# A change to a kernel

A Trainium2 kernel in raw Bass. Each change is traced through the code before it is run; then its result is given, and at the end why.

## The inputs

From the reference program:

~~~python
D_MODEL = 2048
BATCH = 1
SEQ = 256
DEPTH = 1
ALPHA = (2.0 * DEPTH) ** 0.25
BETA = (8.0 * DEPTH) ** -0.25
LN_EPS = 1e-5
RMS_EPS = 1e-6
HG_DK = 128
HG_DV = 128
HG_HEADS = D_MODEL // 128
HG_WIDTH = HG_HEADS * HG_DK
HG_CHUNK = 64
AT_DH = 128
AT_HEADS = D_MODEL // 128
AT_WIDTH = AT_HEADS * AT_DH
KV_RANK = D_MODEL // 8
IDX_HEADS = 16
IDX_DIM = 128
TOPK_MAX = 256
Q_BLOCK = 128
REL_BUCKETS = 32
REL_MAX_DIST = 128
MEM_LEN = 256
MEM_HEADS = 4
MEM_DH = D_MODEL // MEM_HEADS
PEER_HEADS = 8
PEER_NKEYS = 128
PEER_N = PEER_NKEYS * PEER_NKEYS
PEER_DKEY = 256
PEER_TOPK = 16
PEER_BLOCK = 128
IN_SIZES = (HG_WIDTH, HG_WIDTH, HG_WIDTH, HG_WIDTH, AT_WIDTH, KV_RANK, IDX_HEADS * IDX_DIM, IDX_DIM, IDX_HEADS, D_MODEL, D_MODEL)
IN_COLS = sum(IN_SIZES)
kernel_name = 'hgrn2_dsa_peer_gated_hybrid'
_drawn_inputs = setup_inputs
def setup_inputs(seed: int = 0) -> dict:
    key = jax.random.key(seed)
    ks = jax.random.split(key, 32)
    L, D = DEPTH, D_MODEL
    nrm = lambda k, shape, s: jax.random.normal(k, shape, jnp.float32) * s
    return {
        'x': nrm(ks[0], (BATCH, SEQ, D), 1.0),
        'mem': nrm(ks[1], (BATCH, MEM_LEN, D), 1.0),
        'w_in': nrm(ks[2], (L, D, IN_COLS), D ** -0.5),
        'lb_logits': nrm(ks[3], (L + 1, HG_WIDTH), 0.1),
        'hg_norm_g': 1.0 + nrm(ks[4], (L, HG_WIDTH), 0.02),
        'kv_norm_g': 1.0 + nrm(ks[5], (L, KV_RANK), 0.02),
        'ik_norm_g': 1.0 + nrm(ks[6], (L, IDX_DIM), 0.02),
        'ik_norm_b': nrm(ks[7], (L, IDX_DIM), 0.02),
        'w_uk': nrm(ks[8], (L, AT_HEADS, KV_RANK, AT_DH), KV_RANK ** -0.5),
        'w_uv': nrm(ks[9], (L, AT_HEADS, KV_RANK, AT_DH), KV_RANK ** -0.5 * BETA),
        'rel_bias': nrm(ks[10], (REL_BUCKETS, AT_HEADS), 0.5),
        'w_branch_a': nrm(ks[11], (L, HG_WIDTH, D), HG_WIDTH ** -0.5 * BETA),
        'w_branch_b': nrm(ks[12], (L, AT_WIDTH, D), AT_WIDTH ** -0.5 * BETA),
        'w_mix_out': nrm(ks[13], (L, D, D), D ** -0.5 * BETA),
        'ln1_g': 1.0 + nrm(ks[14], (L, D), 0.02),
        'ln1_b': nrm(ks[15], (L, D), 0.02),
        'w_cq': nrm(ks[16], (L, D, D), D ** -0.5),
        'w_ck': nrm(ks[17], (L, D, D), D ** -0.5),
        'w_cv': nrm(ks[18], (L, D, D), D ** -0.5 * BETA),
        'w_co': nrm(ks[19], (L, D, D), D ** -0.5 * BETA),
        'ln2_g': 1.0 + nrm(ks[20], (L, D), 0.02),
        'ln2_b': nrm(ks[21], (L, D), 0.02),
        'w_pq': nrm(ks[22], (L, D, PEER_HEADS * PEER_DKEY), D ** -0.5),
        'peer_keys': nrm(ks[23], (L, PEER_HEADS, 2, PEER_NKEYS, PEER_DKEY // 2), (PEER_DKEY // 2) ** -0.5),
        'peer_u': nrm(ks[24], (L, PEER_N, D), D ** -0.5),
        'peer_v': nrm(ks[25], (L, PEER_N, D), BETA),
        'ln3_g': 1.0 + nrm(ks[26], (L, D), 0.02),
        'ln3_b': nrm(ks[27], (L, D), 0.02),
    }
def setup_inputs(seed=0):
    import zlib
    import numpy as np
    out = dict(_drawn_inputs(seed))
    spreads = {}
    factors = {'hg_norm_g': 5.447,
     'kv_norm_g': 8.0,
     'ik_norm_g': 5.139,
     'ik_norm_b': 6.561,
     'ln3_g': 2.897,
     'ln3_b': 2.826}
    for name, (base, spread) in spreads.items():
        noise = np.random.default_rng([zlib.crc32(name.encode()), seed]).standard_normal(out[name].shape)
        drawn = base * np.exp(spread * noise) if base else spread * noise
        out[name] = jnp.asarray(drawn.astype(out[name].dtype))
    for name, factor in factors.items():
        out[name] = (out[name] * factor).astype(out[name].dtype)
    return out
~~~

## The kernel

This version passes the check below. Parts that the changes do not touch are left out, as marked.

~~~python
import math
from contextlib import ExitStack
import numpy as np
import concourse.bass as bass
from concourse import mybir
F32 = mybir.dt.float32
U32 = mybir.dt.uint32
ALU = mybir.AluOpType
ACT = mybir.ActivationFunctionType
AX = mybir.AxisListType
P = 128
D = 2048
SEQ = 256
TB = SEQ // P
KT = D // P
UN = 256
UPM = D // UN
DEPTH = 1
ALPHA = (2.0 * DEPTH) ** 0.25
# ... lines 20 to 23 left out
CHUNK = 64
# ... lines 25 to 30 left out
MEM_HEADS = 4
MEM_DH = D // MEM_HEADS
PEER_HEADS = 8
NKEYS = 128
PK = 16
NE = PEER_HEADS * PK
BATCH = 4
BATCHES = NE // BATCH
# ... lines 39 to 46 stand in the diff
C_CKV = 5 * D
C_IQ = C_CKV + 256
C_IK = C_IQ + D
# ... lines 50 to 67 left out
PLACE = {(tb, u): tb * UNITS + n for tb in range(TB) for n, u in enumerate(units_of(tb))}
LOADS = len(PLACE)
def stored_at(u):
    for first, kinds, end in ((U_HG, 4, U_CK), (U_GA, 2, U_AQ), (U_AQ, 2, U_WB)):
# ... lines 72 to 75 left out
def steps_in_order():
    order = []
    for tb in range(TB):
# ... lines 79 to 88 left out
        order += [(tb, name, j) for name in ("CQ", "CO") for j in range(4)]
        order += [(tb, "PQ", 0), (tb, "SC", 0), (tb, "PQ", 1)]
        for k in range(2, PEER_HEADS):
            order += [(tb, "PQ", k), (tb, "SC", k - 1)]
# ... lines 93 to 106 stand in the diff
    return 4 // (tb + 1)
K_ID, K_MEAN, K_AMASK, K_RESET, K_CAUS, K_IOTA = 0, 128, 256, 384, 896, 1280
K_ALPHA = 1296
# ... lines 110 to 130 left out
        self.eng, self.sem, self.k = eng, sem, 0
    def link(self, ins):
        ins.then_inc(self.sem, 1)
        self.k += 1
        self.eng.wait_ge(self.sem, self.k)
def trunk_layer(nc, x_tok, x_cols, mem_cols, units, const, hits, rel_bias, lb_logits, hg_norm, ln2_cols, kv_g, ik_g, ik_b,
# ... lines 137 to 139 left out
    with ExitStack() as ctx:
        def sem(name):
            return ctx.enter_context(nc.semaphore(name))
        SIZE = 53200
        arena = ctx.enter_context(nc.sbuf_tensor("arena", [P, SIZE], F32))
        top = [0]
        def take(n):
            top[0] += n
            assert top[0] <= SIZE, top[0]
            return arena[:, top[0] - n:top[0]]
        def inside(region, at, n):
# ... lines 151 to 157 stand in the diff
        scores = take(D)
        picks = take(512)
        ckv_t = take(512)
# ... lines 161 to 164 left out
        gates = [take(NE) for _ in range(TB)]
# ... lines 166 to 168 left out
        i16f = take(32)
        top_s = take(PK)
        pos = take(PK).bitcast(U32)
# ... lines 172 to 180 stand in the diff
        mix_t = oc_t = keys_t = R_M
        ob_t = R_B
        states = H1
        mem_t = inside(rows_area, 0, 4096)
# ... lines 185 to 193 stand in the diff
        ckv, ikw, cn = (inside(R_B, 256 * n, 256) for n in range(3))
        row_kv, row_ikg, row_ikb = inside(R_B, 768, 256), inside(R_B, 1024, 128), inside(R_B, 1152, 128)
        iq = inside(S, 0, 2048)
# ... lines 197 to 210 left out
        diag = inside(S, 0, 4 * P)
        sc2, cand, eq = inside(picks, 0, 256), inside(picks, 256, 256), picks
        ident, mean_m = inside(C, K_ID, P), inside(C, K_MEAN, P)
# ... lines 214 to 219 left out
        mv, mv3 = inside(small, 104, 2), inside(small, 106, 2)
        m8 = inside(small, 108, 8)
        nmax, esum, rec = (inside(small, 116 + 4 * n, 4) for n in range(3))
        eps_ln, eps_rms = inside(small, 128, 1), inside(small, 129, 1)
        rs, rs3 = inside(small, 130, 1), inside(small, 131, 1)
# ... lines 225 to 227 left out
        g8 = inside(small, 176, 8)
        PS = ctx.enter_context(nc.psum_tensor("PS", [P, 8, 512], F32))
        PJ = [PS[:, b, :] for b in range(4)]
        B = [PS[:, 4 + b, :] for b in range(4)]
# ... lines 232 to 242 left out
        proj_done = sem("proj_done")
        evac_done = sem("evac_done")
# ... lines 245 to 262 left out
        ss_done, mv_done, rn_done, cn_done, cn_ps, cn_sb, eps_set, rb_ps, rb_sb = (
            sem(n) for n in ("ss_done", "mv_done", "rn_done", "cn_done", "cn_ps", "cn_sb", "eps_set", "rb_ps", "rb_sb"))
        lbe_done, lbd_done = sem("lbe_done"), sem("lbd_done")
        sidx_ps, relu_sb, acc_done, sel_done = (sem(n) for n in ("sidx_ps", "relu_sb", "acc_done", "sel_done"))
        mixa_done, mixb_done = sem("mixa_done"), sem("mixb_done")
        kv_ps, kv_sb, lg_ps, lg_rd, bias_rd, p_exp, p_ready, pt_ps, pt_sb, ob_ps, ob_sb = (
            sem(n) for n in ("kv_ps", "kv_sb", "lg_ps", "lg_rd", "bias_rd", "p_exp", "p_ready", "pt_ps", "pt_sb", "ob_ps", "ob_sb"))
        z_done, lnv_done, lnr_done, h_done, tr_ps, tr_sb = (
            sem(n) for n in ("z_done", "lnv_done", "lnr_done", "h_done", "tr_ps", "tr_sb"))
        unit_var, ts_ps, ts_sb, tv_sb = (sem(n) for n in ("unit_var", "ts_ps", "ts_sb", "tv_sb"))
        h_final = sem("h_final")
# ... lines 274 to 282 stand in the diff
        @block.sync
        def _(sp):
            def load_unit(tb, u):
                p = PLACE[tb, u]
                if p >= RING:
                    sp.wait_ge(proj_done, p - RING + 1)
                sp.dma_start(W[p % RING], units[stored_at(u)]).then_inc(w_landed[p % RING], 16)
# ... lines 290 to 300 left out
            def load_kept(m):
# ... lines 302 to 305 left out
                there = kv_head[m % 2]
# ... lines 307 to 309 left out
            for n in range(PIECES):
                ks = slice(n * KT // PIECES, (n + 1) * KT // PIECES)
                cols = slice(n * 4096 // PIECES, (n + 1) * 4096 // PIECES)
                sp.dma_start(xt.rearrange("p (k t) -> p k t", k=KT)[:, ks, :], x_block[:, ks, 0:P]).then_inc(x_in[n], 16)
                sp.dma_start(W[0][:, cols], units[U_CKV][:, cols]).then_inc(w_landed[0] if n == PIECES - 1 else w0_in[n], 16)
            for tb in range(TB):
                for u in units_of(tb):
# ... lines 317 to 350 left out
                    if tb == 1 and u == U_MIX + 5:
                        sp.wait_ge(kept_out, 48)
                        for m in range(2):
                            load_kept(m)
                    if tb == 1 and u == U_CQ + 4:
                        sp.wait_ge(h_done, 2)
                        sp.dma_start(ln_g[1], ln_rows[2].partition_broadcast(P)).then_inc(ln_in[1], 16)
                        sp.dma_start(ln_b[1], ln_rows[3].partition_broadcast(P)).then_inc(ln_in[1], 16)
                    if tb == 1 and u in (U_CQ + 6, U_CO):
# ... lines 360 to 367 stand in the diff
                for c in range(4):
                    sp.wait_ge(fin_done, 4 * tb + c + 1)
                    sp.dma_start(out[tb][:, c * 512:(c + 1) * 512], done[:, c * 512:(c + 1) * 512]).then_inc(out_done, 16)
            sp.wait_ge(out_done, 16 * 4 * TB)
        @block.gpsimd
        def _(pool):
            nc.gpsimd.memset(eps_ln, LN_EPS).then_inc(eps_set, 1)
# ... lines 375 to 389 left out
            for n in range(2):
# ... lines 391 to 396 left out
                if n == 0:
                    pool.wait_ge(evac_done, evacuated(0, "CV", UPM - 1))
                    for b in range(2):
                        pool.dma_start(vc_scratch.rearrange("p (m b x) -> p b m x", m=MEM_HEADS, b=2)[:, b],
# ... lines 401 to 437 stand in the diff
            def unit(tb, u, step, at, rows, act_t, width=P, halves=(0, 1), ks=range(KT), inputs=None, cols=UN):
                p, s = PLACE[tb, u], STEP[step]
                w, bank = W[p % RING], PJ[s % 4]
                parts = 2 if not rows or width > P else 1
                for n in [n for n in halves if n < parts]:
                    if n == 0 and ks[0] == 0:
                        if p:
                            pe.wait_ge(w_landed[p % RING], 16 * (p // RING + 1))
# ... lines 446 to 628 left out
            def trunk(tb):
# ... lines 630 to 716 left out
                last = MEM_HEADS - 1
# ... lines 718 to 736 left out
                for k in range(2, PEER_HEADS):
                    queries(tb, k)
                    key_scores(tb, k - 1)
# ... lines 740 to 756 stand in the diff
            fn = nc.scalar.activation
            def mark(ins, s, value):
                ins.then_inc(s, 1)
# ... lines 760 to 775 stand in the diff
                act.wait_ge(proj_done, computed(tb, U_IK))
                bank = bank_of(tb, "S0", 0)
                chain.link(fn(ckv, bank[:, 0:256], ACT.Copy))
# ... lines 779 to 805 left out
            def hg_body(tb, j):
# ... lines 807 to 809 left out
                act.wait_ge(proj_done, computed(tb, u + 1))
                if old:
                    act.wait_ge(f_ready, q)
                elif tb:
                    act.wait_ge(h_final, 1)
# ... lines 815 to 817 left out
                act.wait_ge(proj_done, computed(tb, u + 3))
# ... lines 819 to 826 stand in the diff
                evacuate(tb, "I", j, a_v, bank_of(tb, "I", j))
# ... lines 828 to 830 left out
                else:
                    if tb == 0:
# ... lines 833 to 840 stand in the diff
                bank = bank_of(tb, "G", j)
                mark(fn(a_sg, bank, ACT.Sigmoid), gate_rd, q + 1)
                evacuate(tb, "G", j, a_gr, bank)
                act.wait_ge(f_ready, q + 1)
# ... lines 845 to 859 stand in the diff
                if g >= 2:
                    act.wait_ge(acc_done, g_all - 1)
                mark(fn(relu[g % 2], B[2 + g % 2], ACT.Relu, scale=IDX_DIM ** -0.5), relu_sb, g_all + 1)
            def index_queries(tb, j):
                act.wait_ge(proj_done, computed(tb, U_IQ + 2 * j + 1))
# ... lines 865 to 879 left out
            def exps(tb, g):
# ... lines 881 to 883 left out
                for h in range(n):
                    cols = lg[:, h * width:(h + 1) * width]
# ... lines 886 to 911 left out
            def sparse_body(tb, j):
# ... lines 913 to 920 left out
                for n in range(2):
# ... lines 922 to 926 left out
                        gate_out(1, j)
# ... lines 928 to 934 stand in the diff
                n = tb * 8 + which * 4 + j
# ... lines 936 to 965 left out
            def turned_scaled(tb, q):
                act.wait_ge(ts_ps, 4 * tb + q + 1)
                for k in range(4):
                    f = 4 * q + k
                    ins = fn(h_t[:, f * P:(f + 1) * P], B[q][:, k * P:(k + 1) * P], ACT.Identity,
                             scale=ln2_g[:, f:f + 1], bias=ln2_b[:, f:f + 1])
                ins.then_inc(ts_sb, 1)
            def queries_out(tb, k):
                act.wait_ge(proj_done, computed(tb, U_PQ + k))
                if k >= 2:
                    act.wait_ge(tops_rd, PEER_HEADS * tb + k - 1)
                evacuate(tb, "PQ", k, qp[k % 2], bank_of(tb, "PQ", k)[:, 0:256])
# ... lines 978 to 993 stand in the diff
# ... lines 994 to 1003 left out
                else:
# ... lines 1005 to 1018 stand in the diff
                        act.wait_ge(proj_done, computed(tb, U_GA + 4 * j + 2 * n + 1))
# ... lines 1020 to 1025 left out
                        else:
                            if j >= 2:
                                act.wait_ge(mixa_done, 4 * tb + j - 1)
# ... lines 1029 to 1036 stand in the diff
                    sparse_body(tb, j)
                for g in range(3 * (tb + 1), 4 * (tb + 1)):
                    kv_out(tb, g)
# ... lines 1040 to 1058 stand in the diff
                        act.wait_ge(proj_done, computed(0, U_CV + j))
# ... lines 1060 to 1066 left out
                for m in range(MEM_HEADS):
                    if m:
                        cross_exps(tb, m - 1)
                        cross_turned(tb, m - 1)
# ... lines 1071 to 1088 stand in the diff
                act.wait_ge(ln2c_in, 16)
# ... lines 1090 to 1093 left out
                queries_out(tb, 1)
# ... lines 1095 to 1131 stand in the diff
        @block.vector
        def _(dve):
            chain = Chain(dve, dve_chain)
            v = nc.vector
            link = chain.link
            def mark(ins, s, value):
                ins.then_inc(s, 1)
# ... lines 1139 to 1170 stand in the diff
                link(v.match_replace(rest, vals[:, 0:8], src, TAKEN))
                link(v.max(vals[:, 8:16], rest))
                link(v.max_index(idx[:, 8:16], vals[:, 8:16], rest))
            def choose(tb, k):
                dve.wait_ge(evac_done, evacuated(tb, "SC", k))
                for g in range(2):
                    top16(v16[:, g * PK:(g + 1) * PK], i16[:, g * PK:(g + 1) * PK],
                          scores[:, k * 256 + g * P:k * 256 + (g + 1) * P], sc2[:, g * P:(g + 1) * P])
                link(v.tensor_copy(i16f, i16))
                rows = v16[:, 0:PK].unsqueeze(2).to_broadcast([P, PK, PK])
                other = v16[:, PK:2 * PK].unsqueeze(1).to_broadcast([P, PK, PK])
                link(v.tensor_tensor(cand.rearrange("p (a b) -> p a b", a=PK), rows, other, ALU.add))
                top16(top_s, pos, cand, cand)
                link(v.tensor_scalar(posh[:, 0:PK], pos, 4, None, ALU.logical_shift_right))
                link(v.tensor_scalar(posh[:, PK:2 * PK], pos, PK - 1, None, ALU.bitwise_and))
                link(v.tensor_copy(poshf, posh))
                link(v.tensor_tensor(eq.rearrange("p (r a) -> p r a", a=PK), poshf.unsqueeze(2).to_broadcast([P, 2 * PK, PK]),
                                     C[:, K_IOTA:K_IOTA + PK].unsqueeze(1).to_broadcast([P, 2 * PK, PK]), ALU.is_equal))
                eq4 = eq.rearrange("p (h r a) -> p h r a", h=2, a=PK)
                link(v.tensor_tensor(eq4, eq4, i16f.rearrange("p (h a) -> p h a", h=2).unsqueeze(2).to_broadcast([P, 2, PK, PK]),
                                     ALU.mult))
                link(v.reduce_sum(idxh, eq.rearrange("p (r a) -> p r a", a=PK), AX.X))
                cols = slice(k * PK, (k + 1) * PK)
# ... lines 1194 to 1207 stand in the diff
            mark(v.tensor_tensor(lbr[:, 16:32], lbr[:, 16:32], lbm, ALU.subtract), lbd_done, 1)
            dve.wait_ge(lbe_done, 1)
            link(v.tensor_tensor(lbm, lbr[:, 0:16], lbr[:, 16:32], ALU.add))
# ... lines 1211 to 1213 left out
            def norms(tb):
                dve.wait_ge(evac_done, evacuated(tb, "S0", 0))
# ... lines 1216 to 1223 left out
                cols = ikw[:, 0:P]
# ... lines 1225 to 1232 left out
            def next_states(q):
# ... lines 1234 to 1237 left out
                for g in range(4):
# ... lines 1239 to 1242 left out
                    end = 1024 + g * P + (c + 1) * CHUNK - 1
# ... lines 1244 to 1262 left out
            def hg_body(tb, j):
                q = tb * QUADS + j
                old = j > 0
                dve.wait_ge(evac_done, evacuated(tb, "F", j))
                for g in range(4):
                    cols, h = slice(g * P, (g + 1) * P), 4 * j + g
# ... lines 1269 to 1281 stand in the diff
                dve.wait_ge(evac_done, evacuated(tb, "G", j))
                link(v.tensor_tensor(a_gr, a_gr, a_sg, ALU.mult))
# ... lines 1284 to 1290 stand in the diff
                mid = g3[:, :, CHUNK // 2 - 1:CHUNK // 2].to_broadcast([P, 8, CHUNK])
                end = g3[:, :, CHUNK - 1:CHUNK].to_broadcast([P, 8, CHUNK])
# ... lines 1293 to 1297 left out
                for n, src in enumerate((a_q, a_k, a_q, a_k)):
# ... lines 1299 to 1309 stand in the diff
                lo, hi = in_head(tb, g)
# ... lines 1311 to 1331 left out
            def next_biases(tb, g):
                n, g_all = group(tb), groups_before(tb) + g
                width = 512 // n
                loads = 2 if tb == 0 else 4
# ... lines 1336 to 1367 left out
            def second_norm(tb):
# ... lines 1369 to 1371 left out
                for q in range(4):
                    cols = h_tok[tb][:, q * 512:(q + 1) * 512]
# ... lines 1374 to 1393 left out
            def trunk(tb):
# ... lines 1395 to 1399 left out
                q = QUADS * (tb + 1)
# ... lines 1401 to 1418 stand in the diff
                        mark(v.tensor_tensor(mix_t[:, j * 512:(j + 1) * 512], ga[j % 2], yb[j % 2], ALU.mult), mixa_done, 4 * tb + j + 1)
# ... lines 1420 to 1426 stand in the diff
                    biased(tb, g)
                    normed(tb, g)
# ... lines 1429 to 1477 stand in the diff
                mark(v.bn_aggr(mv3, stats[:, 48:72]), var3_done, tb + 1)
                dve.wait_ge(fin_in, 32)
                for c in range(4):
                    cols = slice(c * 512, (c + 1) * 512)
                    link(v.scalar_tensor_tensor(done[:, cols], parts[c], mv3[:, 0:1], fin_g[:, cols], ALU.subtract, ALU.mult))
                dve.wait_ge(root3_done, tb + 1)
                link(v.reciprocal(rs3, rs3))
                for c in range(4):
# ... lines 1486 to 1498 stand in the diff
    n = w.shape[1] // UN
    return w.reshape(KT, P, n, UN).transpose(2, 1, 0, 3).reshape(n, P, KT * UN)
def kernel(**inputs):
# ... lines 1502 to 1510 left out
    order = [cut(C_CKV, 0), cut(C_IK, 0)]
# ... lines 1512 to 1551 left out
~~~

## The check

Each version is built for the chip and then run in the instruction-level simulator with its race detector on. The run must end, and the outputs must be finite and agree with the reference within bounds. A version can fail by a data race, a semaphore race, a deadlock, NaN or inf, wrong values, a read of memory that it has not written, or a refusal by the build. The simulator fills memory that was never written with NaN and refuses most reads of bytes that still belong to an earlier tile. The race detector takes semaphore waits and drains, with what follows from them, as order. Queue order serves between TensorE's matmuls and transposes, except in the row-tile case below; on another engine it does not order a compute instruction's write after an earlier compute instruction's read, whatever the distance. It also counts as data races, when nothing orders them, two engines on one PSUM bank and 32-partition quadrant, reads included; two matmuls from different row tiles of one tiling mode into one bank and quadrant; and two Pool instructions in which different Q7 cores both read or both write the same 16 partitions, the cores being counted from each operand's start partition. A wait on an engine's compute instruction covers its earlier compute instructions. Most reads of SBUF or PSUM bytes last written under another tensor's name are refused, padding included.

## Change 1, to the kernel above

~~~diff
--- before.py
+++ after.py
@@ -39,8 +39,12 @@
 PIECES = 4
 QUADS = HEADS // 4
 RING = 3
-SLOTS = 3
-WIDE_FROM = NE + PK
+SLOTS = 6
+HALF = 56
+FIRST = 72
+SOON = (NE - FIRST) // 2
+GATED = 112
+LAST = 4
 MASKED = -1e30
 TAKEN = -3e38
 C_HQ, C_HF, C_HI, C_HG, C_AQ = 0, D, 2 * D, 3 * D, 4 * D
@@ -93,14 +97,41 @@
         order.append((tb, "SC", PEER_HEADS - 1))
     return order
 STEP = {s: n for n, s in enumerate(steps_in_order())}
+def on_vector(s):
+    if s < SOON:
+        return True
+    if s % NE >= NE - LAST:
+        return False
+    return s % 2 == 1 if s >= NE + 64 else s % 3 == 2
+def summed_to(s):
+    return sum(on_vector(n) for n in range(s + 1))
+def used_to(s):
+    return s + 1 - summed_to(s)
+def arrivals():
+    order = []
+    for e in range(NE):
+        order.append(("U", e))
+        if e >= FIRST and (e - FIRST) % 2:
+            order.append(("V", (e - FIRST) // 2))
+    late = len(order)
+    order += [("V", SOON + n) for n in range(8)]
+    done = SOON + 8
+    for e in range(NE):
+        order.append(("U", NE + e))
+        upto = SOON + 8 + 7 * (e + 1) // 5
+        order += [("V", s) for s in range(done, upto)]
+        done = upto
+    order += [("V", s) for s in range(done, TB * NE)]
+    return order, late
+ARRIVALS, LATE = arrivals()
 def row_buffers():
-    last, table = [-1] * (SLOTS + 2), []
-    loads = [0] * (SLOTS + 2)
-    for s in range(TB * NE):
-        there = range(SLOTS if s < WIDE_FROM else SLOTS + 2)
-        b = min(there, key=lambda n: last[n])
-        table.append((b, loads[b], last[b]))
-        last[b], loads[b] = s, loads[b] + 1
+    count = SLOTS + 2 * RING
+    held, loads, table = [None] * count, [0] * count, {}
+    taken = [-1] * count
+    for n, row in enumerate(ARRIVALS):
+        b = min(range(SLOTS if n < LATE else count), key=lambda i: taken[i])
+        table[row] = (b, loads[b], held[b])
+        held[b], taken[b], loads[b] = row, n, loads[b] + 1
     return table
 ROWS = row_buffers()
 def group(tb):
@@ -151,7 +182,7 @@
             return region[:, at:at + n]
         w_ring = take(RING * 4096)
         W = [inside(w_ring, 4096 * s, 4096) for s in range(RING)]
-        rows_area = take(2 * SLOTS * D)
+        rows_area = take(SLOTS * D)
         C = take(K_END)
         R_X, R_O, R_M, R_B, H0, H1, acc = (take(D) for _ in range(7))
         S = take(8192)
@@ -172,9 +203,7 @@
         posh = take(2 * PK).bitcast(U32)
         poshf = take(2 * PK)
         idxh = take(2 * PK)
-        dots = [take(BATCH) for _ in range(2)]
-        hg4 = [take(BATCH) for _ in range(2)]
-        gh4 = [take(BATCH) for _ in range(2)]
+        dots = [take(NE) for _ in range(TB)]
         h_tok = [H0, H1]
         xt = R_X
         oh = gate_b = h_t = R_O
@@ -185,9 +214,9 @@
         kc_t = inside(rows_area, 4096, 4096)
         vc_t = inside(rows_area, 8192, 4096)
         table = inside(rows_area, 8192, 1024)
-        u_rows = [inside(rows_area, n * D, D) for n in range(SLOTS)] + [inside(W[1], n * D, D) for n in range(2)]
-        v_rows = [inside(rows_area, (SLOTS + n) * D, D) for n in range(SLOTS)] + [inside(W[2], n * D, D) for n in range(2)]
-        fin_g, fin_b, fin_x = inside(W[0], 0, D), inside(W[0], D, D), R_O
+        rows = [inside(rows_area, n * D, D) for n in range(SLOTS)] + [inside(w_ring, n * D, D) for n in range(2 * RING)]
+        fin_g, fin_b, fin_x = R_M, R_X, R_O
+        sums = [acc, inside(S, 4096, D)]
         a_ex, a_pr = R_M, R_B
         a_sf, a_f, a_g, a_gd, a_gl, a_k, a_q, a_sg = (inside(S, 512 * n, 512) for n in range(8))
         a_v, a_gr, a_t2, a_sq, a_kd, a_at, a_st = (inside(S, 4096 + 512 * n, 512) for n in range(7))
@@ -274,9 +303,9 @@
         cl_ps, cl_rd, ce_done, cp_done, ct_ps, ct_sb, co_ps, co_sb = (
             sem(n) for n in ("cl_ps", "cl_rd", "ce_done", "cp_done", "ct_ps", "ct_sb", "co_ps", "co_sb"))
         chosen, tops_rd, gexp_done, weighed = (sem(n) for n in ("chosen", "tops_rd", "gexp_done", "weighed"))
-        u_in = [sem(f"u_in{n}") for n in range(SLOTS + 2)]
-        v_in = [sem(f"v_in{n}") for n in range(SLOTS + 2)]
+        row_landed = [sem(f"row_landed{n}") for n in range(SLOTS + 2 * RING)]
         dot_done, gelu_done, v_summed, v_used = (sem(n) for n in ("dot_done", "gelu_done", "v_summed", "v_used"))
+        gated, all_summed = sem("gated"), sem("all_summed")
         gh_done, diag_done = sem("gh_done"), sem("diag_done")
         var3_done, root3_done, fin_done = sem("var3_done"), sem("root3_done"), sem("fin_done")
         block = ctx.enter_context(nc.Block())
@@ -360,8 +389,9 @@
                         load_kept(2 if u < U_CO else 3)
                     if u == U_PQ + 2:
                         sp.dma_start(keys_t, keys_cols).then_inc(keys_in, 16)
-            sp.wait_ge(proj_done, LOADS)
+            sp.wait_ge(tops_rd, TB * PEER_HEADS)
             sp.dma_start(fin_g, ln_rows[4].partition_broadcast(P)).then_inc(fin_in, 16)
+            sp.wait_ge(h_final, 2)
             sp.dma_start(fin_b, ln_rows[5].partition_broadcast(P)).then_inc(fin_in, 16)
             for tb in range(TB):
                 done = acc if tb == 0 else fin_x
@@ -401,37 +431,26 @@
                                        vc_t.rearrange("p (b m x) -> p b m x", b=2, m=MEM_HEADS)[:, b]).then_inc(kept_out, 16)
             pool.wait_ge(kept_out, 48)
             pool.wait_ge(co_ps, MEM_HEADS)
-            def row_of(table_rows, s, there, landed):
+            def gather(kind, s):
                 tb, e = divmod(s, NE)
-                b = ROWS[s][0]
+                b, _, before = ROWS[kind, s]
+                if kind == "U" and e % PK == 0:
+                    pool.wait_ge(chosen, s // PK + 1)
+                if before is None:
+                    if b >= SLOTS:
+                        pool.wait_ge(proj_done, max(p for p in range(LOADS) if p % RING == (b - SLOTS) // 2) + 1)
+                elif before[0] == "U":
+                    pool.wait_ge(dot_done, before[1] + 1)
+                elif on_vector(before[1]):
+                    pool.wait_ge(v_summed, summed_to(before[1]))
+                else:
+                    pool.wait_ge(v_used, used_to(before[1]))
                 nc.gpsimd.indirect_dma_start(
-                    out=there[b], out_offset=None, in_=table_rows,
+                    out=rows[b], out_offset=None, in_=peer_u if kind == "U" else peer_v,
                     in_offset=bass.IndirectOffsetOnAxis(ap=experts[tb][:, e:e + 1], axis=0),
-                ).then_inc(landed[b], 16)
-            def gather_u(s):
-                if s % PK == 0:
-                    pool.wait_ge(chosen, s // PK + 1)
-                before = ROWS[s][2]
-                if before >= 0:
-                    pool.wait_ge(dot_done, before + 1)
-                elif s >= WIDE_FROM:
-                    pool.wait_ge(proj_done, LOADS)
-                row_of(peer_u, s, u_rows, u_in)
-            def gather_v(s):
-                before = ROWS[s][2]
-                if before >= NE:
-                    pool.wait_ge(v_used, before - NE + 1)
-                elif before >= 0:
-                    pool.wait_ge(v_summed, before + 1)
-                elif s >= WIDE_FROM:
-                    pool.wait_ge(proj_done, LOADS)
-                row_of(peer_v, s, v_rows, v_in)
-            for s in range(SLOTS):
-                gather_u(s)
-            for s in range(TB * NE):
-                gather_v(s)
-                if s + SLOTS < TB * NE:
-                    gather_u(s + SLOTS)
+                ).then_inc(row_landed[b], 16)
+            for kind, s in ARRIVALS:
+                gather(kind, s)
         @block.tensor
         def _(pe):
             mm = nc.tensor.matmul
@@ -740,17 +759,25 @@
                 key_scores(tb, PEER_HEADS - 1)
             trunk(0)
             trunk(1)
-            pe.wait_ge(h_final, 2)
-            for c in range(4):
-                mm(B[c], C[:, K_ALPHA:K_ALPHA + P], H1[:, c * 512:(c + 1) * 512], start=True, stop=True, skip_group_check=True)
-            for e in range(NE):
-                b, nth, _ = ROWS[NE + e]
-                pe.wait_ge(diag_done, e + 1)
-                pe.wait_ge(v_in[b], 16 * (nth + 1))
-                for c in range(4):
-                    ins = mm(B[c], diag[:, e % 4 * P:(e % 4 + 1) * P], v_rows[b][:, c * 512:(c + 1) * 512],
-                             start=False, stop=True, skip_group_check=True)
-                ins.then_inc(v_used, 1)
+            pe.wait_ge(evac_done, len(STEP))
+            first_used = [1, used_to(NE - 1) + 1]
+            for s in range(SOON, TB * NE):
+                tb, e = divmod(s, NE)
+                Y = PJ if tb else B
+                if not on_vector(s):
+                    n = used_to(s)
+                    b, nth, _ = ROWS["V", s]
+                    pe.wait_ge(diag_done, n)
+                    pe.wait_ge(row_landed[b], 16 * (nth + 1))
+                    for c in range(4):
+                        ins = mm(Y[c], diag[:, n % 4 * P:(n % 4 + 1) * P], rows[b][:, c * 512:(c + 1) * 512],
+                                 start=n == first_used[tb], stop=False, skip_group_check=True)
+                    ins.then_inc(v_used, 1)
+                if e == NE - LAST:
+                    pe.wait_ge(v_summed, summed_to(s))
+                    for c in range(4):
+                        ins = mm(Y[c], ident, sums[tb][:, c * 512:(c + 1) * 512], start=False, stop=False, skip_group_check=True)
+                    ins.then_inc(all_summed, 1)
         @block.scalar
         def _(act):
             chain = Chain(act, act_chain)
@@ -760,16 +787,10 @@
                 act.wait_ge(s, value)
             def evacuate(tb, name, j, dst, src, how=ACT.Copy, scale=1.0):
                 mark(fn(dst, src, how, scale=scale), evac_done, evacuated(tb, name, j))
-            turns = [0]
-            def gelu(b):
-                act.wait_ge(dot_done, BATCH * (b + 1))
-                if b >= 2:
-                    act.wait_ge(v_summed, BATCH * (b - 2) + 1)
-                mark(fn(hg4[b % 2], dots[b % 2], ACT.Gelu), gelu_done, b + 1)
-            def turn():
-                if turns[0] % 2 == 0:
-                    gelu(turns[0] // 2)
-                turns[0] += 1
+            def gelu(n):
+                cols = dots[0][:, 0:HALF] if n == 0 else dots[0][:, HALF:NE]
+                act.wait_ge(dot_done, NE if n else HALF)
+                mark(fn(cols, cols, ACT.Gelu), gelu_done, n + 1)
             def norms(tb):
                 if tb:
                     act.wait_ge(cn_done, 2)
@@ -819,8 +840,6 @@
                 if old:
                     act.wait_ge(qk_ready, q * 4)
                 evacuate(tb, "Q", j, a_q, bank_of(tb, "Q", j))
-                if tb:
-                    turn()
                 act.wait_ge(proj_done, computed(tb, u + 5))
                 if old:
                     act.wait_ge(ot_ps, q)
@@ -833,8 +852,6 @@
                         act.wait_ge(rb_ps, 1)
                         mark(fn(table[0:16, 512:896], B[3][0:16, 0:384], ACT.Copy), rb_sb, 1)
                     turned_keys(tb)
-                if tb:
-                    turn()
                 act.wait_ge(proj_done, computed(tb, u + 7))
                 if old:
                     act.wait_ge(t2_done, q)
@@ -845,15 +862,11 @@
                 mark(fn(a_f, a_f, ACT.Ln), lf_ready, q + 1)
                 if old:
                     mean_roots(q)
-                if tb:
-                    turn()
                 act.wait_ge(g_ready, q + 1)
                 if old:
                     act.wait_ge(st_sb, q)
                 for n, (src, scale) in enumerate(((a_gd, 1.0), (a_gd, -1.0), (a_g, 1.0), (a_gl, 1.0))):
                     mark(fn(a_ex[:, n * 512:(n + 1) * 512], src, ACT.Exp, scale=scale), ex_ready, q * 4 + n + 1)
-                if tb:
-                    turn()
             def relu_out(tb, g):
                 g_all = groups_before(tb) + g
                 act.wait_ge(sidx_ps, g_all + 1)
@@ -928,7 +941,6 @@
                     else:
                         q_out(1, j)
                     attended_out(1, g)
-                    turn()
             def rows_out(tb, name, which, j):
                 u = {"MIX": U_MIX, "CO": U_CO}[name]
                 act.wait_ge(proj_done, computed(tb, u + 2 * j + 1))
@@ -978,16 +990,15 @@
             def scores_out(tb, k):
                 act.wait_ge(tops_rd, PEER_HEADS * tb + k + 1)
                 evacuate(tb, "SC", k, scores[:, k * 256:(k + 1) * 256], bank_of(tb, "SC", k)[:, 0:256])
-            def gate_exps(tb, n):
-                act.wait_ge(chosen, PEER_HEADS * tb + (PEER_HEADS if n else 1))
-                cols = gates[tb][:, PK:NE] if n else gates[tb][:, 0:PK]
-                mark(fn(cols, cols, ACT.Exp), gexp_done, 2 * tb + n + 1)
+            def gate_exps(tb):
+                act.wait_ge(chosen, PEER_HEADS * (tb + 1))
+                mark(fn(gates[tb], gates[tb], ACT.Exp), gexp_done, tb + 1)
             def trunk(tb):
                 norms(tb)
                 for j in range(QUADS):
                     hg_body(tb, j)
                     if (tb, j) == (1, 1):
-                        gate_exps(0, 1)
+                        gate_exps(0)
                 q = QUADS * (tb + 1)
                 if tb == 0:
                     keys_out(0)
@@ -1005,14 +1016,10 @@
                     index_queries(1, 0)
                     decayed_keys(q)
                     index_queries(1, 1)
-                    turn()
                     index_queries(1, 2)
                     squares(q)
-                    turn()
                     index_queries(1, 3)
                     mean_roots(q)
-                    turn()
-                    turn()
                 for j in range(4):
                     for n in range(2):
                         s = 2 * j + n
@@ -1029,8 +1036,8 @@
                             evacuate(tb, "WA", j, yb[j % 2], bank_of(tb, "WA", j))
                         if s < 4 * (tb + 1):
                             relu_out(tb, s)
-                        if tb:
-                            turn()
+                if tb:
+                    gelu(0)
                 q_out(tb, 0)
                 gate_out(tb, 0)
                 for j in range(1, 4):
@@ -1040,19 +1047,13 @@
                     exps(tb, g)
                     probs_out(tb, g)
                     attended_out(tb, g)
-                    if tb:
-                        turn()
                 for j in range(4):
                     act.wait_ge(proj_done, computed(tb, U_WB + 2 * j + 1))
                     if j >= 2:
                         act.wait_ge(mixb_done, 4 * tb + j - 1)
                     evacuate(tb, "WB", j, yb[j % 2], bank_of(tb, "WB", j))
-                    if tb:
-                        turn()
                 for j in range(4):
                     rows_out(tb, "MIX", 0, j)
-                    if tb:
-                        turn()
                 rstd(tb)
                 if tb == 0:
                     for j in range(UPM):
@@ -1071,18 +1072,12 @@
                     cq_out(tb, m)
                     if m:
                         cross_attended(tb, m - 1)
-                        if tb:
-                            turn()
                 last = MEM_HEADS - 1
                 cross_exps(tb, last)
                 cross_turned(tb, last)
                 cross_attended(tb, last)
-                if tb:
-                    turn()
                 for j in range(4):
                     rows_out(tb, "CO", 1, j)
-                    if tb:
-                        turn()
                 load_root()
                 act.wait_ge(lnv_done, 2 * tb + 2)
                 mark(fn(rs, mv[:, 1:2], ACT.Sqrt, bias=eps_ln), lnr_done, 2 * tb + 2)
@@ -1095,37 +1090,34 @@
                 for k in range(2, PEER_HEADS):
                     queries_out(tb, k)
                     scores_out(tb, k - 1)
-                    if k == 2:
-                        gate_exps(tb, 0)
-                    if tb:
-                        turn()
                 scores_out(tb, PEER_HEADS - 1)
             trunk(0)
             trunk(1)
-            while turns[0] < 2 * BATCHES:
-                turn()
-            gate_exps(1, 1)
-            def weigh_rows(e):
-                act.wait_ge(dot_done, NE + e + 1)
-                at = e % 8
-                hg, gh = hg4[at // 4][:, at % 4:at % 4 + 1], gh4[at // 4][:, at % 4:at % 4 + 1]
-                if e < PK:
-                    act.wait_ge(weighed, 3)
-                else:
-                    act.wait_ge(weighed, 4)
-                if e == 0:
-                    act.wait_ge(v_summed, NE)
-                chain.link(fn(hg, dots[at // 4][:, at % 4:at % 4 + 1], ACT.Gelu))
-                mark(fn(gh, gates[1][:, e:e + 1], ACT.Copy, scale=hg), gh_done, e + 1)
-                if e >= 4:
-                    act.wait_ge(v_used, e - 3)
-                mark(fn(diag[:, e % 4 * P:(e % 4 + 1) * P], ident, ACT.Copy, scale=gh), diag_done, e + 1)
-            for e in range(PK):
-                weigh_rows(e)
-            act.wait_ge(var3_done, 1)
-            mark(fn(rs3, mv3[:, 1:2], ACT.Sqrt, bias=eps_ln), root3_done, 1)
-            for e in range(PK, NE):
-                weigh_rows(e)
+            gelu(1)
+            def weigh_row(s):
+                tb, e = divmod(s, NE)
+                gh = gates[tb][:, e:e + 1]
+                if tb:
+                    hg = dots[1][:, e:e + 1]
+                    act.wait_ge(dot_done, s + 1)
+                    chain.link(fn(hg, hg, ACT.Gelu))
+                    mark(fn(gh, gh, ACT.Copy, scale=hg), gh_done, e + 1)
+                if not on_vector(s):
+                    n = used_to(s)
+                    if n > 4:
+                        act.wait_ge(v_used, n - 4)
+                    mark(fn(diag[:, n % 4 * P:(n % 4 + 1) * P], ident, ACT.Copy, scale=gh), diag_done, n)
+            act.wait_ge(gated, 2)
+            for s in range(SOON, NE):
+                if s == GATED:
+                    gate_exps(1)
+                weigh_row(s)
+            act.wait_ge(weighed, 2)
+            for s in range(NE, TB * NE):
+                if s == NE + PK:
+                    act.wait_ge(var3_done, 1)
+                    mark(fn(rs3, mv3[:, 1:2], ACT.Sqrt, bias=eps_ln), root3_done, 1)
+                weigh_row(s)
             load_root()
             act.wait_ge(var3_done, 2)
             mark(fn(rs3, mv3[:, 1:2], ACT.Sqrt, bias=eps_ln), root3_done, 2)
@@ -1139,32 +1131,33 @@
                 dve.wait_ge(s, value)
             def dot(s):
                 tb, e = divmod(s, NE)
-                b, nth, _ = ROWS[s]
-                dve.wait_ge(u_in[b], 16 * (nth + 1))
-                if tb and e >= 8:
-                    dve.wait_ge(gh_done, e - 7)
-                mark(v.tensor_tensor_reduce(u_rows[b], u_rows[b], h_tok[tb], 1.0, 0.0, ALU.mult, ALU.add,
-                                            dots[s % 8 // 4][:, s % 4:s % 4 + 1]), dot_done, s + 1)
-            def dot_batch(n):
-                for e in range(BATCH):
-                    dot(BATCH * n + e)
-            def sum_batch(n):
+                b, nth, _ = ROWS["U", s]
+                dve.wait_ge(row_landed[b], 16 * (nth + 1))
+                mark(v.tensor_tensor_reduce(rows[b], rows[b], h_tok[tb], 1.0, 0.0, ALU.mult, ALU.add, dots[tb][:, e:e + 1]),
+                     dot_done, s + 1)
+            def add_row(s):
+                tb, e = divmod(s, NE)
+                b, nth, _ = ROWS["V", s]
+                if tb:
+                    dve.wait_ge(gh_done, e + 1)
+                dve.wait_ge(row_landed[b], 16 * (nth + 1))
+                mark(v.scalar_tensor_tensor(sums[tb], rows[b], gates[tb][:, e:e + 1], sums[tb], ALU.mult, ALU.add),
+                     v_summed, summed_to(s))
+            def gate(n):
+                cols = slice(HALF, NE) if n else slice(0, HALF)
                 dve.wait_ge(gelu_done, n + 1)
-                gh = gh4[n % 2]
-                link(v.tensor_tensor(gh, gates[0][:, n * BATCH:(n + 1) * BATCH], hg4[n % 2], ALU.mult))
-                for e in range(BATCH):
-                    s = BATCH * n + e
-                    b, nth, _ = ROWS[s]
-                    dve.wait_ge(v_in[b], 16 * (nth + 1))
-                    mark(v.scalar_tensor_tensor(acc, v_rows[b], gh[:, e:e + 1], acc, ALU.mult, ALU.add), v_summed, s + 1)
-            turns = [0]
-            def turn():
-                n, second = divmod(turns[0], 2)
-                if second:
-                    sum_batch(n)
-                else:
-                    dot_batch(n)
-                turns[0] += 1
+                mark(v.tensor_tensor(gates[0][:, cols], gates[0][:, cols], dots[0][:, cols], ALU.mult), gated, n + 1)
+            at = [0]
+            def turn(n):
+                end = min(at[0] + n, LATE)
+                for kind, s in ARRIVALS[at[0]:end]:
+                    if kind == "U":
+                        dot(s)
+                    else:
+                        if s == 0:
+                            gate(0)
+                        add_row(s)
+                at[0] = end
             def top16(vals, idx, src, rest):
                 link(v.max(vals[:, 0:8], src))
                 link(v.max_index(idx[:, 0:8], vals[:, 0:8], src))
@@ -1194,14 +1187,12 @@
                 link(v.tensor_tensor(gates[tb][:, cols], top_s, top_s[:, 0:1].to_broadcast([P, PK]), ALU.subtract))
                 mark(v.scalar_tensor_tensor(experts[tb][:, cols], idxh[:, 0:PK], float(NKEYS), idxh[:, PK:2 * PK],
                                             ALU.mult, ALU.add), chosen, PEER_HEADS * tb + k + 1)
-            def weigh(tb, n):
-                dve.wait_ge(gexp_done, 2 * tb + n + 1)
-                heads = PEER_HEADS - 1 if n else 1
-                cols = (gates[tb][:, PK:NE] if n else gates[tb][:, 0:PK]).rearrange("p (h r) -> p h r", r=PK)
-                link(v.reduce_sum(g8[:, 0:heads], cols, AX.X))
-                link(v.reciprocal(g8[:, 0:heads], g8[:, 0:heads]))
-                mark(v.tensor_tensor(cols, cols, g8[:, 0:heads].unsqueeze(2).to_broadcast([P, heads, PK]), ALU.mult),
-                     weighed, 2 * tb + n + 1)
+            def weigh(tb):
+                dve.wait_ge(gexp_done, tb + 1)
+                cols = gates[tb].rearrange("p (h r) -> p h r", r=PK)
+                link(v.reduce_sum(g8, cols, AX.X))
+                link(v.reciprocal(g8, g8))
+                mark(v.tensor_tensor(cols, cols, g8.unsqueeze(2).to_broadcast([P, PEER_HEADS, PK]), ALU.mult), weighed, tb + 1)
             dve.wait_ge(row_in, 32)
             link(v.tensor_tensor(lbm, lbr[:, 0:16], lbr[:, 16:32], ALU.max))
             link(v.tensor_tensor(lbr[:, 0:16], lbr[:, 0:16], lbm, ALU.subtract))
@@ -1269,13 +1260,13 @@
                     link(v.tensor_scalar(a_f[:, cols], a_sf[:, cols], omlb[:, h:h + 1], lb[:, h:h + 1], ALU.mult, ALU.add))
                 mark(v.tensor_scalar(a_k, a_f, -1.0, 1.0, ALU.mult, ALU.add), f_ready, q + 1)
                 if tb:
-                    turn()
+                    turn(2)
                 if old:
                     masked_scores(q)
                     next_states(q)
                     gated_sums(q)
                 if tb:
-                    turn()
+                    turn(2)
                 if tb and j < 2:
                     choose(0, 4 + 2 * j)
                 dve.wait_ge(gate_rd, q + 1)
@@ -1284,7 +1275,7 @@
                 if old:
                     normed_out(q)
                 if tb:
-                    turn()
+                    turn(2)
                 dve.wait_ge(lf_ready, q + 1)
                 link(v.tensor_tensor_scan(a_g, C[:, K_RESET:K_RESET + 512], a_f, 0.0, ALU.mult, ALU.add))
                 g3 = a_g.rearrange("p (c t) -> p c t", t=CHUNK)
@@ -1299,11 +1290,11 @@
                     mark(v.tensor_tensor(a_pr[:, n * 512:(n + 1) * 512], src, a_ex[:, n * 512:(n + 1) * 512], ALU.mult),
                          qk_ready, q * 4 + n + 1)
                 if tb:
-                    turn()
+                    turn(2)
                 if tb and j < 2:
                     choose(0, 5 + 2 * j)
                 if (tb, j) == (1, 1):
-                    weigh(0, 1)
+                    weigh(0)
             def accumulate_scores(tb, g):
                 n, g_all = group(tb), groups_before(tb) + g
                 width = 512 // n
@@ -1401,18 +1392,18 @@
                 masked_scores(q)
                 next_states(q)
                 if tb:
-                    turn()
+                    turn(4)
                 gated_sums(q)
                 if tb:
-                    turn()
+                    turn(4)
                 normed_out(q)
                 if tb:
-                    turn()
+                    turn(4)
                 for s in range(8):
                     if s < 4 * (tb + 1):
                         accumulate_scores(tb, s)
                     if s == 0 and tb:
-                        turn()
+                        turn(2)
                     if s % 2:
                         j = s // 2
                         dve.wait_ge(evac_done, evacuated(tb, "WA", j))
@@ -1420,7 +1411,7 @@
                     if s == 4 * (tb + 1) - 1:
                         select(tb)
                     if tb:
-                        turn()
+                        turn(2)
                 groups = 4 * (tb + 1)
                 next_biases(tb, 0)
                 for g in range(groups):
@@ -1429,49 +1420,42 @@
                     if g + 1 < groups:
                         next_biases(tb, g + 1)
                     if tb:
-                        turn()
+                        turn(3)
                 for j in range(4):
                     dve.wait_ge(evac_done, evacuated(tb, "WB", j))
                     cols = slice(j * 512, (j + 1) * 512)
                     link(v.tensor_tensor(yb[j % 2], gate_b[:, cols], yb[j % 2], ALU.mult))
                     mark(v.tensor_tensor(mix_t[:, cols], mix_t[:, cols], yb[j % 2], ALU.add), mixb_done, 4 * tb + j + 1)
                     if tb:
-                        turn()
+                        turn(4)
                 dve.wait_ge(xtok_in[tb], 16)
                 for j in range(4):
                     add_residual(tb, "MIX", 0, j)
                     if tb and j < 3:
-                        turn()
+                        turn(4)
                 first_norm(tb)
                 if tb:
-                    turn()
+                    turn(4)
                 for m in range(MEM_HEADS):
                     cross_head(tb, m)
                     if tb:
-                        turn()
+                        turn(3)
                 for j in range(4):
                     add_residual(tb, "CO", 1, j)
                     if tb and j < 3:
-                        turn()
+                        turn(3)
                 second_norm(tb)
+                if tb:
+                    turn(4)
                 choose(tb, 0)
                 final_rows(tb)
+                link(v.tensor_scalar(sums[tb], h_tok[tb], ALPHA, None, ALU.mult))
             trunk(0)
-            link(v.tensor_scalar(acc, H0, ALPHA, None, ALU.mult))
             for k in range(1, 4):
                 choose(0, k)
-            weigh(0, 0)
             trunk(1)
-            turn()
-            for k in range(1, PEER_HEADS):
-                if turns[0] < 2 * BATCHES:
-                    turn()
-                choose(1, k)
-                if k == 1:
-                    weigh(1, 0)
-            while turns[0] < 2 * BATCHES:
-                turn()
-            weigh(1, 1)
+            turn(LATE)
+            gate(1)
             def last_norm(tb, parts, done):
                 for c in range(4):
                     link(v.bn_stats(stats[:, 48 + 6 * c:54 + 6 * c], parts[c]))
@@ -1486,13 +1470,23 @@
                     cols = slice(c * 512, (c + 1) * 512)
                     mark(v.scalar_tensor_tensor(done[:, cols], done[:, cols], rs3, fin_b[:, cols], ALU.mult, ALU.add),
                          fin_done, 4 * tb + c + 1)
-            for e in range(PK):
-                dot(NE + e)
-            last_norm(0, [acc[:, c * 512:(c + 1) * 512] for c in range(4)], acc)
-            for e in range(PK, NE):
-                dot(NE + e)
-            dve.wait_ge(v_used, NE)
-            last_norm(1, B, fin_x)
+            for kind, s in ARRIVALS[LATE:]:
+                if kind == "U":
+                    dot(s)
+                    if s % 8 == 1 and s // 8 - NE // 8 < PEER_HEADS - 1:
+                        choose(1, s // 8 - NE // 8 + 1)
+                else:
+                    if s == GATED + 8:
+                        weigh(1)
+                    if s == NE + PK:
+                        dve.wait_ge(all_summed, 1)
+                        dve.wait_ge(v_used, used_to(NE - 1))
+                        last_norm(0, B, acc)
+                    if on_vector(s):
+                        add_row(s)
+            dve.wait_ge(all_summed, 2)
+            dve.wait_ge(v_used, used_to(TB * NE - 1))
+            last_norm(1, PJ, fin_x)
 def columns(a):
     return a.reshape(a.shape[0], KT, P).transpose(2, 1, 0).reshape(P, KT * a.shape[0])
 def as_units(w):
~~~

### Trace

1. The hunks in order.
- Constants: `SLOTS` 3→6, `HALF=56`, `FIRST=72`, `SOON=28`, `GATED=112`, `LAST=4`.
- `on_vector`, `summed_to`, `used_to`, `arrivals`, and one row table over 12 buffers.
- Arena: `rows_area` becomes `SLOTS * D`; `dots` is two takes of 128; `hg4`/`gh4` go.
- `rows` spans `rows_area` and all of `w_ring`; `fin_g` moves to `R_M`, `fin_b` to `R_X`; `sums` adds S 4096..6144.
- Semaphores: `row_landed` ×12, `gated`, `all_summed`.
- SP: waits before the `fin_g` and `fin_b` loads.
- Pool: one gather loop.
- PE: weighted rows of both blocks, B for block 0 and PJ for block 1.
- ACT: the `turn()` calls go; `gelu(n)`, `gate_exps(tb)`, `weigh_row`.
- DVE: `dot`, `add_row`, `gate`, `turn(n)`, `weigh(tb)`, and a final loop over arrivals.

2. The arrival table. U0..U73 come first, then V0 at index 74. Each odd offset from 72 adds one V, and e=127 adds V27. `LATE` = 128+28 = 156. Then V28..V35 follow. For e=0, `upto` = 36+1 = 37, giving V36. For e=66, 36+93 = 129, giving V128, long after U128. For e=127, 36+179 = 215, and the tail holds V215..V255. Each V is listed once, in increasing order, after its U.

3. Buffers. Indices below 156 rotate over slots 0..5. Indices 156..161 take 6..11, whose `taken` is -1, and index 162 returns to slot 0. Slots 6,7 are W[0], 8,9 W[1], 10,11 W[2]. The first gather there waits `proj_done` for the largest p with `p % RING == (b - SLOTS) // 2`, so the last unit in that ring place has been read. Later gathers wait `dot_done`, `v_summed` or `v_used` for the previous holder. Those consumers waited for `row_landed[b]` at `16 * (nth + 1)`, so no two loads on one semaphore are in flight. This respects the Trainium skill's DMA page: only the full increment means that all data landed, and it advises one semaphore per in-flight slot.

4. Is `rows_area` free at the first gather? Its extent is unchanged at 6·2048 words. Pool still waits `kept_out` 48 and `co_ps` 4. The old program wrote rows over this same extent after those waits.

5. Arena space. `dots` adds 256 words, and 24 words (three pairs of 4) are removed, so growth is 232 words. The takes at lines 161 to 164 and 166 to 168 and `K_END` are left out, so the total against 53200 cannot be formed.

6. Could ACT's `gelu(0)` deadlock? It waits `dot_done` 56. DVE turns in trunk(1): the heads give 4·8 = 32; three turns of 4 give 44; s=0 gives 48, and s=4 gives 56. All are U entries. DVE needs from ACT by then only results, `relu_out` and "WA" among them, that ACT issues before `gelu(0)`. DVE reaches index 74 at the turn after group 4 (62+5·3 = 77) and runs `gate(0)`, waiting `gelu_done` 1. ACT has already passed `gelu(0)` before any `exps`. It closes.

7. Rows 0..27 need gates 0..27, all within `HALF`=56. `weigh(0)` at (1,1) precedes them; `gate_exps(0)` waits `chosen` 8, and `choose(0, 7)` stands just before `weigh(0)` in the same body. The remaining turns total 62+24+16+12+4+12+9+4 = 143, and `turn(LATE)` finishes 156. `gate(1)` then waits `gelu_done` 2; ACT's `gelu(1)` waits `dot_done` 128, met at index 154.

8. The final loop. U129 runs `choose(1,1)`, U137 `choose(1,2)`, and U177 (177//8-16 = 6) `choose(1,7)`, so `chosen` is 16. Pool's U144 needs `chosen` 10, given at U129; U176 needs 12, given at U153. U128 needs 9, from `choose(1,0)` in trunk(1).

9. Could `gate_exps(1)` and `weigh(1)` cross? ACT stops at s=112 for `chosen` 16. Before U177 only V up to 36+68-1 = 103 are listed, so PE and ACT can serve every buffer holder up to that point. V120 arrives with e=60, after U177. DVE waits there for `gexp_done` 2, which ACT gives at s=112. ACT then waits `weighed` 2 after s=127. No cycle.

10. PE counts. `summed_to(127)` = 28 + (29,32..122: 32) = 60, so `used_to(127)` = 68 and `first_used` = [1, 69]. s=28 gives 28%3=1, hence n=1 and `start` true on B[0..3]. s=128 goes to DVE (128%3=2), and s=129 gives n=69, starting PJ. At s=124, PE uses its own row, then waits `v_summed` for rows through 122 and adds `ident` times `sums[tb]`. Rows 125..127 are PE's, because of `LAST`, so no vector addition follows the fold. Block 1's last vector row is 251, also before 252.

11. Does `stop=False` throughout lose the result? The Trainium skill's PSUM page says `last_mm` behaves like no flag, and a synchronised read of a partial sum is allowed. DVE waits `all_summed` and `v_used` before reading. The calls carry `skip_group_check=True`.

12. Diag slots: `n % 4` is rewritten after `v_used` reaches n-4 for n>4, exactly the previous user. For n≤4, S 0..512 was last used in the trunks; ACT has waited `gated` 2, after DVE's trunk(1).

13. Bank conflicts. PE writes B only after `evac_done` reaches `len(STEP)` and `diag_done` 1, and `diag_done` follows `gated` 2. Thus ACT and DVE reads of B are past. At V144 DVE reads B while PE writes PJ: banks 4..7 against 0..3. PJ was evacuated under the same wait.

14. `last_norm(0)` at V144 waits `v_used` 68 and `all_summed` 1, then `root3_done` 1. ACT issues that root at s=144, after rows 128..143. Their dots are done (U128..U143 precede V128), and PE holds no further DVE wait until 252. So ACT reaches the root, and DVE proceeds. `acc` is overwritten only after PE's fold has read it, by `all_summed`.

15. In-place gates of block 1: ACT waits `weighed` 2, applies Gelu to `dots[1]` after `dot_done` with `chain.link`, then scales `gates[1]`. `add_row` waits `gh_done` e+1. `dots` columns are written once by `dot`, so removing the old `gh_done` wait in `dot` leaves no reuse.

16. Moved final rows. `fin_g` overwrites `keys_t` in `R_M` after `tops_rd` 16. The wait in `scores_out` before evacuating indicates that it counts finished key scores. `fin_b` overwrites `R_X` after also waiting `h_final` 2. Other users of `R_X` stand in lines left out.

17. `sums[1]` at S 4096..6144 is written after `final_rows(1)` and `choose(1, 0)`. The printed users there, `a_v`, `a_gr`, `a_t2`, `a_sq`, end with the heads. Where `qp` and the cross-attention pieces lie is in lines 197 to 210, left out. `choose(1,0)` has waited for `evac_done` of "SC" 0, which orders ACT's earlier work and the PE work feeding it, but not later `qp` traffic.

18. Removed ACT waits: `gate_exps(tb, 0)` waited `chosen` 1 or 9. Rewriting `scores` in block 1 is still guarded by `chosen` 8 at (1,1). The removed `turn()` waits guarded `dots` and `hg4`: `hg4` is gone, and `dot` writes each `dots` column once.

19. Forecast. The counts, buffer reuse, PSUM banks and cross-engine waits close. The riskiest new access is `sums[1]` in S; its printed users are ordered by the `evac_done` wait in `choose(1, 0)`, with the unseen layout and arena total as residual risk. A pass is expected.

Verdict before the run: it passes the check (chance of passing: 77 in 100).

### Result

The version passed the check. It also gave the right result on a Trainium2 chip.

## Why change 1 passed

A near version failed with a data race:

~~~text
RaceCondition: Single-core race (core 0)
WRITE(arena) without proper synchronization with prior op WRITE(arena) that updates w_landed0 to 1312, but this WRITE only waited on w_landed0 >= 1296. Both are SDMA packets (numbered per (queue, engine) ring, over the whole run, in the order their producers registered them): prior is packets on HWDGE queue of SP (qSPDynamicHW) engines 0,1,2,3,4,5,6,7,8,9,10,11,12,13,14,15 (#298 on engine 0); current is packets on SWDGE queue 0 (qPoolDynamic) engines 0,1,2,3,4,5,6,7,8,9,10,11,12,13,14,15 (#174 on engine 0): different DMA queues, and nothing but a waited semaphore orders packets across queues.  [cut]
[cut]
~~~

From that version to this one:

~~~diff
--- before.py
+++ after.py
@@ -439,5 +439,5 @@
                 if before is None:
                     if b >= SLOTS:
-                        pool.wait_ge(proj_done, LOADS - RING + (b - SLOTS) // 2 + 1)
+                        pool.wait_ge(proj_done, max(p for p in range(LOADS) if p % RING == (b - SLOTS) // 2) + 1)
                 elif before[0] == "U":
                     pool.wait_ge(dot_done, before[1] + 1)
@@ -761,4 +761,5 @@
             trunk(1)
             pe.wait_ge(evac_done, len(STEP))
+            first_used = [1, used_to(NE - 1) + 1]
             for s in range(SOON, TB * NE):
                 tb, e = divmod(s, NE)
@@ -771,5 +772,5 @@
                     for c in range(4):
                         ins = mm(Y[c], diag[:, n % 4 * P:(n % 4 + 1) * P], rows[b][:, c * 512:(c + 1) * 512],
-                                 start=s == (SOON, NE)[tb], stop=False, skip_group_check=True)
+                                 start=n == first_used[tb], stop=False, skip_group_check=True)
                     ins.then_inc(v_used, 1)
                 if e == NE - LAST:
~~~

The place most easily broken is the first gather into `w_ring`. Buffers 6 and 7 lie in `W[0]`, and `before` is `None` there, so only one `proj_done` wait protects the bytes. This version waits for `max(p for p in range(LOADS) if p % RING == (b - SLOTS) // 2) + 1`, the last unit that this ring place holds.

The near version used `LOADS - RING + (b - SLOTS) // 2 + 1`, which matches only if `LOADS` is a multiple of 3. Its message fits that: `w_landed0` 1312 is the 82nd load, p = 243, while the gather was ordered only after 1296, the 81st, p = 240. So `LOADS` is 244 or 245, and the wait (242 or 243) falls short of the 244 that p = 243 needs. The deciding rule is in the message and the DMA page of the Trainium skill: only a waited semaphore orders DMAs of different queues.

The near version also had `start=s == (SOON, NE)[tb]`. Row 128 goes to VectorE (128 % 3 = 2), so no block 1 matmul would have cleared the `has_written` bits in `PJ`. `first_used` gives 69, which row 129 carries. That fault's effect was not run.

The trace in hindsight. Step 3 decided it, with step 10 for `start`. Step 8 is false in "U176 needs 12, given at U153": `choose(1,3)` runs at U145 and gives 12, while U153 gives 13. The order still closes. Steps 5, 16 and 17 rested on left-out lines: the arena total, other users of `R_X`, and the place of `qp`. The build and the simulator run settle the space and show no race there; the chip result shows right values only.

To carry over. When new DMAs take over a ring whose load count need not divide by its depth, compute the last load of each place and wait for its reader. When rows are split between engines, check that the row carrying `start` goes to TensorE.
